# A change to a kernel

A Trainium2 kernel in raw Bass. Each change is traced through the code before it is run; then its result is given, and at the end why.

## The inputs

From the reference program:

~~~python
D_MODEL = 1024
BATCH = 1
SEQ = 256
DEPTH = 2
MIX_WIDTH = D_MODEL
ATT_WIDTH = MIX_WIDTH // 2
FOURIER_WIDTH = MIX_WIDTH - ATT_WIDTH
N_HEADS = 8
HEAD_DIM = ATT_WIDTH // (2 * N_HEADS)
V_HEAD_DIM = 2 * HEAD_DIM
N_FGROUPS = 4
FGROUP_DIM = FOURIER_WIDTH // N_FGROUPS
IN_COLS = 3 * ATT_WIDTH + FOURIER_WIDTH
D_FF = ((8 * D_MODEL + 3 * 256 - 1) // (3 * 256)) * 256
Q_BLOCK = 128
LN_EPS = 1e-5
SUBLN_EPS = 1e-5
ALPHA = (2.0 * DEPTH) ** 0.25
BETA = (8.0 * DEPTH) ** -0.25
LAMBDA_STD = 0.1
DEPTH_2 = 1
N_ATTN_HEADS = 8
HEAD_DIM_2 = 64
ATTN_WIDTH = N_ATTN_HEADS * HEAD_DIM_2
N_CONV_GROUPS = 8
CONV_GROUP_DIM = 64
CONV_WIDTH = N_CONV_GROUPS * CONV_GROUP_DIM
CONV_KSIZE = 3
D_FF_2 = 2816
N_SUBLAYERS = 3
N_MOD = 3
EPS = 1e-6
FFN_RES_WEIGHT = 0.5
MIX_IN_WIDTH = 3 * CONV_WIDTH + 3 * ATTN_WIDTH + 2 * D_MODEL
_drawn_inputs = setup_inputs
def setup_inputs(seed=0):
    out = dict(first_inputs(seed))
    for name, value in second_inputs(seed + 1).items():
        if name != "x":
            out[name + "_2"] = value
    return out
def setup_inputs(seed=0):
    import zlib
    import numpy as np
    out = dict(_drawn_inputs(seed))
    spreads = {}
    factors = {'ln_in_g': 4.515,
     'ln_in_b': 3.253,
     'lam_params': 4.548,
     'subln_g': 8.0,
     'b_f': 8.0,
     'ln1_g': 3.511,
     'ln1_b': 3.409,
     'ln2_g': 3.604,
     'ln2_b': 3.498,
     'norm1_g_2': 8.0,
     'norm2_g_2': 7.262,
     'b_merge_2': 8.0,
     'norm3_g_2': 64.0,
     'final_g_2': 7.961,
     'w_attn_out_2': 3.144}
    for name, (base, spread) in spreads.items():
        noise = np.random.default_rng([zlib.crc32(name.encode()), seed]).standard_normal(out[name].shape)
        drawn = base * np.exp(spread * noise) if base else spread * noise
        out[name] = __import__('jax').numpy.asarray(drawn.astype(out[name].dtype))
    for name, factor in factors.items():
        out[name] = (out[name] * factor).astype(out[name].dtype)
    return out
~~~

## The kernel

This version passes the check below. Parts that the changes do not touch are left out, as marked.

~~~python
import math
from contextlib import ExitStack
import numpy as np
import concourse.bass as bass
from concourse import mybir
F32 = mybir.dt.float32
F32R = mybir.dt.float32r
ALU = mybir.AluOpType
ACT = mybir.ActivationFunctionType
AX_X = mybir.AxisListType.X
P = 128
S = 256
D = 1024
KT = D // P
DEPTH = 2
# ... lines 16 to 18 left out
VD = 64
GROUPS = 4
# ... lines 21 to 23 left out
CH = 2048
# ... lines 25 to 31 left out
SHIFT_SCALE = 2 * KT
HALF = 512
ALPHA = (2.0 * DEPTH) ** 0.25
# ... lines 35 to 39 left out
LNI_G, LNI_B, C_COL, B_ADA, NORM_G, B_MERGE, CONV_W = 0, 8, 16, 24, 96, 120, 136
# ... lines 41 to 45 left out
COS = S // 2 + 1
HUGE = 3.0e38
V0, V1, Q0, K0, Q1, K1, U0, U1, O0, G0 = 0, 1, 2, 3, 4, 5, 6, 7, 8, 12
def fused_blocks(nc, x, stream, ada, w_f, layer_params, common_params, rows, consts32, out):
    with ExitStack() as ctx:
        def sb(name, shape, dt=F32):
            return ctx.enter_context(nc.sbuf_tensor(name, shape, dt))
        def sem(name):
            return ctx.enter_context(nc.semaphore(name))
# ... lines 55 to 76 left out
        small = sb("small", [P, 224])
# ... lines 78 to 83 left out
        def view(n, **dims):
            at = used[0]
            used[0] += n
            assert used[0] <= WORK
            return work[:, at:at + n]
        gate_act = view(2 * S)
        hidden = view(2 * S)
        ffn_end = used[0]
        used[0] = ffn_end
        qT = view(4 * S).rearrange("p (k n) -> p k n", k=4)
        kT = view(4 * S).rearrange("p (k n) -> p k n", k=4)
        used[0] += D
        attn_end = used[0]
        used[0] = attn_end + KT * ADA_COLS
        gate_rest = view(2 * S)
        up_sum = view(2 * S)
        used[0] = attn_end
        u_s = view(GROUPS * S).rearrange("p (g n) -> p g n", g=GROUPS)
        heads_at = used[0]
        spectrum = view(2 * GROUPS * P).rearrange("p (f n) -> p f n", f=2)
        y_full = view(2 * S).rearrange("p (b n) -> p b n", b=2)
        used[0] = heads_at
        probs = view(3 * 4 * S).rearrange("p (b c m n) -> p b c m n", b=3, c=2, m=2)
        gate_sums = work[:, used[0]:used[0] + D]
        on_s = view(2 * 2 * S).rearrange("p (f m n) -> p f m n", f=2, m=2)
        lam_prod = view(2 * HD)
        v_at = used[0]
# ... lines 111 to 117 stand in the diff
        ada_raw = work[:, attn_end:attn_end + KT * ADA_COLS].rearrange("p (k n) -> p k n", k=KT)
        used[0] = attn_end
        gate_b = view(4 * S).rearrange("p (k n) -> p k n", k=4)
        gate_c = view(4 * S).rearrange("p (k n) -> p k n", k=4)
        branch = work[:, attn_end:attn_end + KT * S].rearrange("p (k n) -> p k n", k=KT)
        vpad = view(4 * (S + 2)).rearrange("p (k n) -> p k n", k=4)
        conv_y = view(4 * S).rearrange("p (k n) -> p k n", k=4)
# ... lines 125 to 128 left out
        soft = [view(384), view(384), view(384)]
        soft_hi = [buf[:, :, :].rearrange("p k n -> p (k n)")[:, 0:384] for buf in (hid_hi, hid_hi2)]
        soft_lo = [buf[:, :, :].rearrange("p k n -> p (k n)")[:, 0:384] for buf in (hid_lo, hid_lo2)]
        log_a = view(4 * 384).rearrange("p (b n) -> p b n", b=4)
# ... lines 133 to 137 left out
        dft_cos, dft_sin = c32[:, DFT_S:DFT_S + COS], c32[:, DFT_S + COS:DFT_S + S]
# ... lines 139 to 141 left out
        neg_max = small[:, 0:12].rearrange("p (b c m) -> p b c m", b=3, c=2)
        inv_sums, ratios = small[:, 12:14], small[:, 14:16]
        lam_sum, lam_exp, neg_lam, subg = small[:, 16:18], small[:, 18:20], small[:, 20:21], small[:, 21:22]
        head_eps, head_var, head_rstd = (small[:, a:a + 16].rearrange("p (f a) -> p f a", f=2) for a in (24, 40, 56))
        head_ms = small[:, 72:88].rearrange("p (f a) -> p f a", f=2)
        sums = small[:, 160:192].rearrange("p (h c m) -> p h c m", h=HEADS, c=2)
        bn = small[:, 88:112].rearrange("p (b s) -> p b s", b=4)
        moments = small[:, 112:116].rearrange("p (m a) -> p m a", m=2)
        spread = small[:, 116:118]
# ... lines 151 to 156 stand in the diff
        banks = ctx.enter_context(nc.psum_tensor("bank", [P, 8, 512], F32))
        B = [banks[:, i, :] for i in range(8)]
        GATE, UP = banks[:, 0:2, :], banks[:, 2:4, :]
        RES = B[4:8]
        SCORES = B[4:8]
        XT = B[2:6]
# ... lines 163 to 168 left out
        chunk_done = sem("chunk_done")
# ... lines 170 to 198 left out
        bn_done = sem("bn_done")
        moments_ready = sem("moments_ready")
        squares_done = sem("squares_done")
        spread_ready = sem("spread_ready")
        left_done = sem("left_done")
        left_gated = sem("left_gated")
# ... lines 205 to 210 stand in the diff
        offset_ready = sem("offset_ready")
        first_z_ready = sem("first_z_ready")
        y_ready = sem("y_ready")
# ... lines 214 to 254 left out
        folded_ready = sem("folded_ready")
        first_done = sem("first_done")
        y_bias_ready = sem("y_bias_ready")
        spectrum_done = sem("spectrum_done")
# ... lines 259 to 264 stand in the diff
        z_done = sem("z_done")
        soft_step = sem("soft_step")
        soft_raw = sem("soft_raw")
        tri_ready = sem("tri_ready")
# ... lines 269 to 295 left out
        def back(n):
            return n if n < 2 * DEPTH else n - 1
        def half_of(n, m):
            return 2 * n + m if n not in (4, 5) else 4 + n + 2 * m
# ... lines 300 to 306 stand in the diff
        def landed(t, j):
            return 16 * (t + (j // SLOTS + 1))
        MIX_T = (DEPTH * LAYER_CHUNKS + 3 * FT) // SLOTS
        FFN1_T = DEPTH * LAYER_CHUNKS // SLOTS
# ... lines 311 to 314 left out
        def _(sp):
            for b in range(4):
                sp.dma_start(h[:, b // 2, b % 2 * HALF:(b % 2 + 1) * HALF],
                             x[b // 2 * P:(b // 2 + 1) * P, b % 2 * HALF:(b % 2 + 1) * HALF]).then_inc(x_landed[b], 16)
# ... lines 319 to 334 left out
            for b in range(4):
                sp.wait_ge(out_ready, b + 1)
                sp.dma_start(out[b // 2 * P:(b // 2 + 1) * P, b % 2 * HALF:(b % 2 + 1) * HALF],
                             z[:, b // 2, b % 2 * HALF:(b % 2 + 1) * HALF]).then_inc(stored, 16)
            sp.wait_ge(stored, 64)
        @block.gpsimd
        def _(pool):
# ... lines 342 to 346 left out
            def load_gain_rows(n):
                for a in range(2):
                    pool.dma_start(gain_rows[:, a, :], rows[LN_ROWS + 2 * n + a:LN_ROWS + 2 * n + a + 1, :]
                                   .broadcast_to([P, D])).then_inc(gain_rows_landed, 16)
            def residual_stream(n, chunks):
                pool.wait_ge(gain_rows_landed, 32 * n + 32)
                pool.wait_ge(x_ready, 8 * n + 8)
                pool.wait_ge(lo_ready, chunks)
                pool.wait_ge(z_ready, Z_MADE[n + 1])
                pool.wait_ge(first_z_ready, 2 * n + 2)
                for b in range(4):
                    cols = slice(b % 2 * HALF, (b % 2 + 1) * HALF)
                    nc.gpsimd.tensor_tensor(h[:, b // 2, cols], z[:, b // 2, cols], gain_rows[:, 0, cols], ALU.mult)\
                        .then_inc(h_scaled, 1)
                for b in range(4):
                    cols = slice(b % 2 * HALF, (b % 2 + 1) * HALF)
# ... lines 363 to 386 left out
            for l in range(DEPTH):
                residual_stream(2 * l, 3 * LT * l + (4 if l > 0 else 3))
                if l == 0:
                    for i in range(3):
                        pool.dma_start(gate_rows[:, i, :], rows[GATE_ROWS + i:GATE_ROWS + i + 1, :]
                                       .broadcast_to([P, D])).then_inc(gate_rows_landed, 16)
# ... lines 393 to 410 left out
        def _(pe):
# ... lines 412 to 420 left out
            def projection(t, j, bank, xh, xl, ks=range(KT), order=tuple(range(KT)), natural=False, before=None):
# ... lines 422 to 424 left out
                for i in ks:
# ... lines 426 to 428 left out
                    for n in range(2):
                        cols = slice(n * P, (n + 1) * P)
# ... lines 431 to 436 left out
                if ks[-1] == KT - 1:
                    last.then_inc(chunk_done, 1)
# ... lines 439 to 447 left out
            def split_projection(t, j, pair):
                pe.wait_ge(lo_ready, 3 * t + (j + 1))
                wh, wl = chunk(w_hi, j % SLOTS, KT), chunk(w_lo, j % SLOTS, KT)
                for k in range(KT):
                    for n in range(2):
                        cols = slice(n * P, (n + 1) * P)
# ... lines 454 to 457 left out
                last.then_inc(chunk_done, 1)
# ... lines 459 to 520 left out
            def to_residual(t, j, source, first, before=lambda k: None, rows=range(2), banks=range(4), stop=False,
# ... lines 522 to 525 left out
                for i in rows:
                    k = tiles[i]
                    before(k)
                    for b in banks:
                        cols = slice(b % 2 * HALF + part.start, b % 2 * HALF + part.stop)
                        tokens = slice(b // 2 * P, (b // 2 + 1) * P)
# ... lines 532 to 581 left out
            def last_downs(n, t, j, step):
# ... lines 583 to 587 left out
                last_to_residual(n, t, j, ((hid_hi, hid_lo, (0, 1)), (hid_hi2, hid_lo2, (0, 1))), between=between,
                                 spare=B[0] if n in HALVED else None)
# ... lines 590 to 611 left out
            def sum_gates(f, pair, free=lambda c: None):
                for c in range(2):
                    free(c)
                    at = SHIFT_SCALE * P + c * HALF
# ... lines 616 to 639 left out
            for l in range(DEPTH):
# ... lines 641 to 652 left out
                def transpose_a(h):
                    bank = B[3] if h < 4 else B[0]
# ... lines 655 to 662 left out
                def values(h):
                    pe.wait_ge(aT_ready, 8 * l + (h + 1))
                    bank = B[2 + h // 4]
                    for m in range(2):
                        at = m * S + h % 4 * VD
# ... lines 668 to 683 left out
                def fourier_features(f):
                    pe.wait_ge(folded_ready, 4 * l + 2 * f + 2)
                    for g in (2 * f, 2 * f + 1):
                        for c in range(2):
                            at = (2 * (g % 2) + c) * P
# ... lines 689 to 692 left out
                def fourier_tokens(f):
                    pe.wait_ge(spectrum_kept, 2 * l + f + 1)
                    bank = B[2] if f == 0 else B[0]
                    if f == 0:
                        pe.wait_ge(y_bias_ready, l + 1)
                    for g in range(2):
                        for table, c, n in ((dft_cos, 0, COS), (dft_sin, 1, S - COS)):
                            at, of = g * S + c * COS, (2 * g + c) * P
# ... lines 701 to 710 left out
                def mixed_tile(k):
                    if k >= 4:
                        pe.wait_ge(mix_f_ready, 4 * l + (k - 3))
                    else:
                        pe.wait_ge(mix_a_ready, 2 * l + (k // 2 + 1))
                def mixed_row(i, tile, banks=range(4)):
                    to_residual(t, O0 + i, (mix_hi, mix_lo, (tile - tile % 2, tile - tile % 2 + 1)), i == 0,
                                mixed_tile, rows=(tile % 2,), banks=banks,
# ... lines 719 to 778 left out
                for g in range(GROUPS):
                    first_token(g)
                fourier_features(0)
                fourier_features(1)
                mixed_row(1, 2)
                fourier_tokens(0)
# ... lines 785 to 795 stand in the diff
                else:
                    pe.wait_ge(tables_kept, 4)
                ffn(t, G0, l, 2 * l + 1, True)
            sum_gates(1, B[0:2], lambda c: pe.wait_ge(gate_ready, FT * DEPTH))
# ... lines 800 to 809 left out
            def z_scores(p):
                if p >= 1:
                    pe.wait_ge(capped, 2 * p)
                for i, (cols, keys) in enumerate(((slice(0, S), 0), (slice(S, S + P), P))):
                    for u in range(2):
                        r = u * VD
                        q, k = qT[r:r + VD, p, :], kT[r:r + VD, p, :]
                        last = nc.tensor.matmul(B[2 + u][:, cols], k[:, keys:keys + P], q[:, keys:S], start=i == 0,
# ... lines 818 to 820 left out
            def remainders(h):
# ... lines 822 to 826 left out
                bank = B[4 + h % 2]
# ... lines 828 to 833 left out
            def values2(p):
                if p >= 2:
                    pe.wait_ge(o2_ready, p - 1)
                bank = B[6 + p % 2]
# ... lines 838 to 856 left out
            for j in range(6, 13):
                bank = B[j % 2]
# ... lines 859 to 888 left out
            def out_projection(j, banks, xh, xl, first_tile, ready):
                pe.wait_ge(lo_ready, 3 * t + (j + 1))
                wh, wl = chunk(w_hi, (j) % SLOTS, 4), chunk(w_lo, (j) % SLOTS, 4)
                for k in range(4):
                    ready(k)
                    for n in range(4):
                        cols = slice(n * P, (n + 1) * P)
# ... lines 896 to 898 left out
                last.then_inc(chunk_done, 1)
# ... lines 900 to 915 left out
        def _(act):
            def split(t, j, first=False):
                act.wait_ge(raw_landed[j % SLOTS], landed(t, j))
                if not first:
                    act.wait_ge(chunk_done, 3 * t + (j - 2))
                nc.scalar.activation(w_hi[j % SLOTS][:, :], raw[j % SLOTS][:, :], ACT.Copy).then_inc(hi_ready, 1)
            def split_half(t, j, half):
                cols = slice(half * (CH // 2), (half + 1) * (CH // 2))
                if half == 0:
                    act.wait_ge(raw_landed[j % SLOTS], landed(t, j))
                    act.wait_ge(chunk_done, 3 * t + (j - 2))
# ... lines 927 to 929 left out
            def input_full(n, gain, shift, ks=range(KT)):
                for k in ks:
                    act.wait_ge(transposed, 4 * back(n) + k // 2 + 1)
                    source = XT[k // 2][:, k % 2 * S:(k % 2 + 1) * S]
# ... lines 934 to 941 left out
                    if k >= CASTS:
                        act.wait_ge(x_full_ready, 7 * back(n) + k)
                        nc.scalar.activation(x_hi[:, k, :], x_full[:, k % 4, :], ACT.Copy).then_inc(last_hi_ready, 1)
            def first_scaled(n):
# ... lines 946 to 949 left out
                for b in range(2):
                    cols = slice(b * HALF, (b + 1) * HALF)
# ... lines 952 to 960 left out
            def sums_of_squares(n, banks=range(4)):
                for b in banks:
                    cols = slice(b % 2 * HALF, (b % 2 + 1) * HALF)
                    if b == 3 and n in HALVED:
                        act.wait_ge(left_summed, HALVED.index(n) + 1)
                        nc.scalar.activation(z[:, 1, HALF:HALF + S], h[:, 1, HALF:HALF + S], ACT.Square,
                                             scale=D ** -0.5, accum_out=left_square).then_inc(left_squared, 1)
                        cols = slice(HALF + S, D)
# ... lines 969 to 974 left out
            def ffn(t, j, f, final=False):
                def gate_rest_out(t, j):
                    act.wait_ge(chunk_done, 3 * t + (j + 1))
# ... lines 978 to 983 left out
                def up_rest_out(t, j, n):
                    act.wait_ge(chunk_done, 3 * t + (j + 2))
# ... lines 986 to 992 left out
                def step(t, j, n):
# ... lines 994 to 998 left out
                    act.wait_ge(chunk_done, 3 * t + (j + 3))
# ... lines 1000 to 1008 left out
                act.wait_ge(chunk_done, 3 * t + (j + 2))
# ... lines 1010 to 1018 left out
                act.wait_ge(chunk_done, 3 * t + (j + 5))
# ... lines 1020 to 1031 left out
            def keep_shift_rows(f):
                act.wait_ge(shifts_reduced, QUARTERS * (f + 1))
                nc.scalar.activation(shift_rows, SHIFTS, ACT.Copy).then_inc(shift_rows_kept, 1)
# ... lines 1035 to 1048 left out
            def first_quarter(q):
                cols = slice(q * (CH // 4), (q + 1) * (CH // 4))
# ... lines 1051 to 1059 left out
            for l in range(DEPTH):
                t = LT * l
                def keep_tokens(j, out):
                    act.wait_ge(chunk_done, 3 * t + (j + 1))
                    for m in range(2):
                        nc.scalar.activation(out[:, m, :], B[m][:, :], ACT.Copy).then_inc(proj_evac, 1)
                def keep_fourier(j):
                    f = j - U0
                    act.wait_ge(chunk_done, 3 * t + (j + 1))
                    nc.scalar.activation(u_s[:, 2 * f:2 * f + 2, :], B[1][:, :].rearrange("p (g n) -> p g n", g=2),
                                         ACT.Copy).then_inc(proj_evac, 1)
                def keep_query(j):
                    act.wait_ge(chunk_done, 3 * t + (j + 1))
                    for n in range(2):
                        k, bank = (n, B[2]) if j == Q0 else (n + 2, B[0])
# ... lines 1075 to 1077 left out
                def keep_key(j):
                    act.wait_ge(chunk_done, 3 * t + (j + 1))
                    half, bank = (0, B[3]) if j == K0 else (1, B[0])
# ... lines 1081 to 1083 left out
                def keep_tables(l, pair):
                    for c in range(2):
                        act.wait_ge(tables_done, 2 * l + c + 1)
                        nc.scalar.activation(tables[:, c, :], pair[c][:, :], ACT.Copy).then_inc(tables_kept, 1)
                def exps(h, maps=range(2)):
                    for c in maps:
                        act.wait_ge(biased, 16 * l + 2 * h + c + 1)
                        for m in range(2):
                            p = probs[:, h % 3, c, m, :]
                            last = nc.scalar.activation(p, p, ACT.Exp, bias=neg_max[:, h % 3, c, m:m + 1], scale=-1.0,
                                                        accum_out=sums[:, h, c, m:m + 1])
                        last.then_inc(probs_ready, 1)
                def keep_aT(h):
                    bank = B[3] if h < 4 else B[0]
# ... lines 1098 to 1100 left out
                    nc.scalar.activation(aT_s[:, h % 2, :, :].rearrange("p k n -> p (k n)"), bank[:, :], ACT.Copy)\
                        .then_inc(aT_ready, 1)
                def keep_spectrum(f):
                    act.wait_ge(spectrum_done, 2 * l + f + 1)
# ... lines 1105 to 1114 stand in the diff
                def head_squares(f):
                    act.wait_ge(o_done, 8 * l + 4 * f + 4)
                    nc.scalar.activation(on_s[:, f, :, :].rearrange("p m n -> p (m n)"), B[2 + f][:, :], ACT.Square)\
                        .then_inc(osq_done, 1)
                def mix_attention(f):
                    act.wait_ge(onT_done, 2 * l + (f + 1))
                    nc.scalar.activation(mix_hi[:, 2 * f:2 * f + 2, :],
                                         B[2 + f][:, :].rearrange("p (e n) -> p e n", e=2), ACT.Copy,
# ... lines 1123 to 1183 left out
                split(t, 10)
                mix_attention(1)
                keep_spectrum(0)
# ... lines 1187 to 1195 stand in the diff
                first_scaled(2 * l + 1)
                split(t, 13)
                if l > 0:
# ... lines 1199 to 1223 left out
            for j in range(6):
                act.wait_ge(chunk_done, 3 * t + j + 1)
                if j < 2:
                    if j == 1:
                        for m in range(2):
                            nc.scalar.activation(v_mix[:, m, :], B[m][:, :], ACT.Copy).then_inc(proj_evac, 1)
# ... lines 1230 to 1235 left out
                nc.scalar.activation(out, QK_PAIRS[j][:, :, S:2 * S], ACT.Copy, scale=scale).then_inc(proj_evac, 1)
                split(t, j + 3)
            def log1p_exp(h):
# ... lines 1239 to 1246 left out
                nc.scalar.activation(buf, buf, ACT.Ln, bias=1.0).then_inc(soft_step, 1)
            def soft_round(h):
# ... lines 1249 to 1251 left out
                nc.scalar.activation(soft_hi[h % 2], soft[h % 3], ACT.Copy).then_inc(soft_hi_ready, 1)
# ... lines 1253 to 1255 left out
            def heads_hi(p):
                act.wait_ge(o2_done, 2 * p + 2)
                nc.scalar.activation(mix_hi[:, p, :], B[6 + p % 2][:, 0:S], ACT.Copy).then_inc(o2_hi, 1)
            def conv_round(n):
                act.wait_ge(conv_step, 4 * n + 4)
                nc.scalar.activation(mix_hi[:, 4 + n, :], conv_y[:, n, :], ACT.Copy).then_inc(conv_hi, 1)
            nc.scalar.preload_act_table_set("natural_log_exp_and_others")
            for c in range(7):
# ... lines 1264 to 1269 left out
                if c < 4:
                    act.wait_ge(chunk_done, 3 * t + j + 1)
# ... lines 1272 to 1284 left out
            for j in range(12, 20):
                tiles = (sig_a, sig_b)[(j - 12) // 4][:, 2 * (j % 4):2 * (j % 4) + 2, :]
                act.wait_ge(chunk_done, 3 * t + j + 1)
                nc.scalar.activation(tiles, PAIRS[(j - 11) % 4][:, :, S:2 * S], ACT.Copy).then_inc(gate_half_kept, 1)
                split(t, j + 3)
                act.wait_ge(gate_half_summed, j - 11)
                for n in range(2):
                    at = B_MERGE + 8 * ((j - 12) // 4) + 2 * (j % 4) + n
# ... lines 1293 to 1319 left out
        def _(dve):
            def split(t, j):
                dve.wait_ge(hi_ready, 3 * t + (j + 1))
                nc.vector.tensor_tensor(w_lo[j % SLOTS][:, :], raw[j % SLOTS][:, :],
                                        w_hi[j % SLOTS][:, :].bitcast(F32), ALU.subtract).then_inc(lo_ready, 1)
            def split_part(t, j, first, end):
                cols = slice(first * (CH // 4), end * (CH // 4))
                dve.wait_ge(hi_ready, 3 * t + (j + 1))
                last = nc.vector.tensor_tensor(w_lo[j % SLOTS][:, cols], raw[j % SLOTS][:, cols],
                                               w_hi[j % SLOTS][:, cols].bitcast(F32), ALU.subtract)
                if end == 4:
                    last.then_inc(lo_ready, 1)
            def tile_of(buffer, b):
# ... lines 1333 to 1338 stand in the diff
                else:
# ... lines 1340 to 1358 stand in the diff
                    layer_stats(n, b)
                    if b == 2 and n < 2 * DEPTH:
                        first_offset(n)
            def first_offset(n):
                dve.wait_ge(inv_root_ready, 2 * n + 1)
                nc.vector.scalar_tensor_tensor(offset, moments[:, 0, 0:1], -1.0, inv_root[:, 0:1], ALU.mult, ALU.mult)\
                    .then_inc(offset_ready, 1)
            def layer_scaled(n):
                dve.wait_ge(inv_root_ready, 2 * n + 2)
# ... lines 1368 to 1374 stand in the diff
                halves = n in HALVED
                at = HALVED.index(n) if halves else 0
# ... lines 1377 to 1383 stand in the diff
                    gated_left(RES[3][:, 0:S], 1, left_added)
                for b in range(4):
                    cols = slice(b % 2 * HALF, (b % 2 + 1) * HALF)
                    if b == 3 and halves:
                        dve.wait_ge(left_done, at + 1)
                        dve.wait_ge(left_added, at + 1)
                        gated_left(B[1 if n == 7 else 0][:, 0:S], 2, left_summed)
                        if n < 8:
                            rms_scaled(n, 0, (0,))
                        cols = RIGHT
                    bank_summed(n, b, chunks)
                    nc.vector.scalar_tensor_tensor(z[:, b // 2, cols], RES[b][:, HALF - (cols.stop - cols.start):HALF],
                                                   factor, gate_rows[:, i, cols], ALU.mult, ALU.mult).then_inc(gated, 1)
                    dve.wait_ge(gated, 4 * i + b + 1)
                    nc.vector.tensor_tensor(h[:, b // 2, cols], h[:, b // 2, cols], z[:, b // 2, cols], ALU.add)\
                        .then_inc(summed, 1)
                    if b == 2:
                        sum_of_squares(n, 0)
# ... lines 1402 to 1412 stand in the diff
                    return
                dve.wait_ge(squares_done, 4 * (n - 5) + 2 * m + 2)
                nc.vector.tensor_scalar(spread[:, m:m + 1], squares[:, 2 * m:2 * m + 1], squares[:, 2 * m + 1:2 * m + 2],
                                        RMS_EPS, ALU.add, ALU.add).then_inc(spread_ready, 1)
            def rms_scaled(n, m, banks=range(4)):
                dve.wait_ge(inv_root_ready, half_of(n, m) + 1)
                for b, start, stop in LAST_Z if m == 1 else ((0, 0, HALF), (1, 0, HALF)):
                    if b not in banks:
                        continue
                    nc.vector.tensor_scalar(piece_of(z, b, start, stop), piece_of(h, b, start, stop),
                                            inv_root[:, m:m + 1], None, ALU.mult).then_inc(z_ready, 1)
            def rms_norm(n, t, j):
                if n == 5:
                    split_part(t, j, 0, 1)
                else:
                    rms_scaled(n, 0, (1,) if n in HALVED else (0, 1))
# ... lines 1429 to 1440 left out
            def input_split(n, ks):
                for k in ks:
# ... lines 1443 to 1448 left out
                    nc.vector.tensor_tensor(x_lo[:, k, :], x_full[:, k % 4, :], x_hi[:, k, :].bitcast(F32),
                                            ALU.subtract).then_inc(x_ready, 1)
# ... lines 1451 to 1453 left out
            def keep_shifts(f):
                dve.wait_ge(shifts_turned, f + 1)
                nc.vector.tensor_tensor(mods[:, MODS * f:MODS * f + SHIFT_SCALE].rearrange("p (g c) -> p g c", g=QUARTERS),
                                        SHIFTS.rearrange("p (c g r) -> p g c r", g=QUARTERS, r=HD)[:, :, :, 0],
                                        cp[:, B_ADA + MODS * f:B_ADA + MODS * f + SHIFT_SCALE]
                                        .rearrange("p (g c) -> p g c", g=QUARTERS), ALU.add).then_inc(ada_kept, 1)
# ... lines 1460 to 1470 left out
            def ffn(t, j, f, with_ada, final=False):
                def gate_summed(n):
                    dve.wait_ge(gate_rest_kept, n + 1)
                    rest = gate_rest.rearrange("p (a n) -> p a n", a=2)
                    nc.vector.tensor_tensor(rest, GATE[:, :, 0:S], rest, ALU.add).then_inc(gate_ready, 1)
                def after_up(n, first=False):
                    dve.wait_ge(up_rest_kept, n + 1)
                    rest = up_sum.rearrange("p (a n) -> p a n", a=2)
                    nc.vector.tensor_tensor(rest, UP[:, :, 0:S], rest, ALU.add).then_inc(up_ready, 1)
# ... lines 1480 to 1483 left out
                    nc.vector.tensor_tensor(hidden, gate_act, up_sum, ALU.mult).then_inc(hidden_ready, 1)
# ... lines 1485 to 1490 left out
                def ada_tile(i):
# ... lines 1492 to 1494 left out
                    nc.vector.tensor_scalar(acc, ada_raw[:, 0, :], c_act[:, 0:1], None, ALU.mult).then_inc(ada_step, 1)
                    for k in range(1, KT):
                        dve.wait_ge(ada_step, KT * a + k)
                        nc.vector.scalar_tensor_tensor(acc, ada_raw[:, k, :], c_act[:, k:k + 1], acc, ALU.mult,
                                                       ALU.add).then_inc(ada_step, 1)
                def step(t, j, n, i):
# ... lines 1501 to 1504 left out
                    dve.wait_ge(chunk_done, 3 * t + (j + 3))
# ... lines 1506 to 1520 left out
                dve.wait_ge(chunk_done, 3 * t + (j + 5))
# ... lines 1522 to 1545 left out
            for l in range(DEPTH):
                t = LT * l
                layer_scaled(2 * l)
                if l == 0:
# ... lines 1550 to 1553 left out
                    nc.vector.tensor_tensor(w_lo[0][:, 0:CH // 2], raw[0][:, 0:CH // 2],
                                            w_hi[0][:, 0:CH // 2].bitcast(F32), ALU.subtract).then_inc(first_half_lo, 1)
                    dve.wait_ge(hi_ready, 1)
                    nc.vector.tensor_tensor(w_lo[0][:, CH // 2:], raw[0][:, CH // 2:],
                                            w_hi[0][:, CH // 2:].bitcast(F32), ALU.subtract).then_inc(lo_ready, 1)
# ... lines 1559 to 1589 left out
                def combine(h):
# ... lines 1591 to 1593 left out
                    nc.vector.scalar_tensor_tensor(ratios, sums[:, h, 0, :], neg_lam, inv_sums, ALU.mult, ALU.mult)\
                        .then_inc(ratios_ready, 1)
                    dve.wait_ge(ratios_ready, 8 * l + h + 1)
                    for m in range(2):
                        nc.vector.scalar_tensor_tensor(probs[:, h % 3, 0, m, :], probs[:, h % 3, 1, m, :],
                                                       ratios[:, m:m + 1], probs[:, h % 3, 0, m, :], ALU.mult,
                                                       ALU.add).then_inc(a_ready, 1)
                def fold(f):
                    g = slice(2 * f, 2 * f + 2)
                    dve.wait_ge(proj_evac, 8 * l + 7 + f)
                    dve.wait_ge(o_done, 8 * l + 8)
                    for c, op in ((0, ALU.add), (1, ALU.subtract)):
                        nc.vector.tensor_tensor(folded[:, c, g, :], u_s[:, g, 1:P + 1], u_s[:, g, S - 1:P - 1:-1], op)\
                            .then_inc(folded_ready, 1)
                def bias_columns():
                    dve.wait_ge(first_done, l + 1)
# ... lines 1610 to 1627 stand in the diff
                    nc.vector.tensor_tensor(mix_lo[:, 4 + g, :], y_full[:, g % 2, :], mix_hi[:, 4 + g, :].bitcast(F32),
                                            ALU.subtract).then_inc(mix_f_ready, 1)
                def head_variance(f):
                    at = 4 * l + 2 * f
                    s0 = sums[:, 4 * f:4 * f + 4, 0, :].rearrange("p h m -> p m h")
                    eps = head_eps[:, f, :].rearrange("p (m h) -> p m h", m=2)
                    nc.vector.scalar_tensor_tensor(eps, s0, VD * SUBLN_EPS, s0, ALU.mult, ALU.mult)\
# ... lines 1635 to 1638 left out
                    dve.wait_ge(head_step, at + 2)
                    nc.vector.tensor_tensor(head_var[:, f, :], head_ms[:, f, :], head_eps[:, f, :], ALU.add)\
                        .then_inc(head_var_ready, 1)
                def head_scaled(f):
                    dve.wait_ge(head_rstd_ready, 2 * l + f + 1)
                    nc.vector.tensor_tensor(on_s[:, f, :, :].rearrange("p m (h n) -> p (m h) n", n=VD),
                                            B[2 + f][:, :].rearrange("p (a n) -> p a n", n=VD),
                                            head_rstd[:, f, :].unsqueeze(2).broadcast_to([P, 8, VD]), ALU.mult)\
                        .then_inc(on_ready, 1)
                def mix_attention(f):
                    dve.wait_ge(mix_a_hi, 2 * l + (f + 1))
                    nc.vector.scalar_tensor_tensor(mix_lo[:, 2 * f:2 * f + 2, :],
                                                   B[2 + f][:, :].rearrange("p (e n) -> p e n", e=2), subg,
                                                   mix_hi[:, 2 * f:2 * f + 2, :].bitcast(F32), ALU.mult,
                                                   ALU.subtract).then_inc(mix_a_ready, 1)
                dve.wait_ge(lam_exp_ready, l + 1)
                nc.vector.tensor_scalar(neg_lam, lam_exp[:, 1:2], lam_exp[:, 0:1], lp[l][:, LAM_INIT:LAM_INIT + 1],
                                        ALU.subtract, ALU.subtract).then_inc(neg_lam_ready, 1)
# ... lines 1657 to 1710 left out
            def last_rows(m):
                for b in (2 * m, 2 * m + 1):
                    nc.vector.scalar_tensor_tensor(tile_of(z, b), tile_of(h, b), moments[:, m, 0:1],
                                                   gain_rows[:, 0, b % 2 * HALF:(b % 2 + 1) * HALF], ALU.subtract,
                                                   ALU.mult).then_inc(y_ready, 1)
                dve.wait_ge(inv_root_ready, half_of(4, m) + 1)
                for b in (2 * m, 2 * m + 1):
                    dve.wait_ge(y_ready, b + 1)
                    nc.vector.scalar_tensor_tensor(tile_of(h, b), tile_of(z, b), inv_root[:, m:m + 1],
                                                   gain_rows[:, 1, b % 2 * HALF:(b % 2 + 1) * HALF], ALU.mult,
                                                   ALU.add).then_inc(h_ready, 1)
# ... lines 1722 to 1768 left out
            def softplus(h):
# ... lines 1770 to 1772 left out
                nc.vector.scalar_tensor_tensor(soft[h % 3], log_a[:, h % 4, :], 0.0, remain[:, h % 2, :], ALU.max,
                                               ALU.add).then_inc(soft_raw, 1)
            def log_sigmoid(h):
                nc.vector.scalar_tensor_tensor(log_a[:, h % 4, :], log_a[:, h % 4, :], 0.0, remain[:, h % 2, :],
                                               ALU.min, ALU.subtract).then_inc(log_sig_ready, 1)
# ... lines 1778 to 1781 left out
            def subtract_remainder(h):
                dve.wait_ge(rem_done, h + 1)
                dve.wait_ge(log_sig_ready, h + 1)
                nc.vector.tensor_tensor(log_a[:, h % 4, :], log_a[:, h % 4, :], B[4 + h % 2][:, 0:384],
                                        ALU.subtract).then_inc(log_a_ready, 1)
# ... lines 1787 to 1922 left out
def kernel(**inputs):
# ... lines 1924 to 1926 left out
    chunks = []
# ... lines 1928 to 1948 left out
        for at, v in ((LN1_G, a["ln1_g"][l]), (LN1_B, a["ln1_b"][l]), (LN2_G, a["ln2_g"][l]),
                      (LN2_B, a["ln2_b"][l]), (B_F, a["b_f"][l])):
# ... lines 1951 to 1979 left out
~~~

## The check

Each version is built for the chip and then run in the instruction-level simulator with its race detector on. The run must end, and the outputs must be finite and agree with the reference within bounds. A version can fail by a data race, a semaphore race, a deadlock, NaN or inf, wrong values, a read of memory that it has not written, or a refusal by the build. The simulator fills memory that was never written with NaN and refuses most reads of bytes that still belong to an earlier tile.

## Change 1, to the kernel above

~~~diff
--- before.py
+++ after.py
@@ -111,7 +111,6 @@
         v_s = view(2 * ATT).rearrange("p (m n) -> p m n", m=2)
         used[0] = v_at
         folded = view(2 * GROUPS * P).rearrange("p (c g n) -> p c g n", c=2, g=GROUPS)
-        cosines = view(GROUPS * COS).rearrange("p (g n) -> p g n", g=GROUPS)
         aT_s = work[:, 0:4 * S].rearrange("p (b k n) -> p b k n", b=2, k=2)
         shift_rows = hidden
         ada_acc = work[:, ffn_end:ffn_end + ADA_STEPS * ADA_COLS]
@@ -151,6 +150,7 @@
         inv_root = small[:, 118:120]
         neg_half = small[:, 192:200]
         squares = small[:, 124:128]
+        bn_halves = small[:, 200:218].rearrange("p (b s) -> p b s", b=3)
         left_square, partial = small[:, 129:130], small[:, 130:131]
         y_bias = small[:, 132:136]
         offset = small[:, 128:129]
@@ -205,6 +205,7 @@
         left_added = sem("left_added")
         left_summed = sem("left_summed")
         left_squared = sem("left_squared")
+        left_measured = sem("left_measured")
         partial_ready = sem("partial_ready")
         neg_half_ready = sem("neg_half_ready")
         inv_root_ready = sem("inv_root_ready")
@@ -259,6 +260,7 @@
         spectrum_kept = sem("spectrum_kept")
         y_done = sem("y_done")
         cosines_kept = sem("cosines_kept")
+        mirrored = sem("mirrored")
         y_full_ready = sem("y_full_ready")
         mix_f_hi = sem("mix_f_hi")
         mix_f_ready = sem("mix_f_ready")
@@ -300,7 +302,7 @@
         FIRST_Z = {0: 0, 1: 1, 2: 2, 3: 3, 5: 4}
         Z_MADE = {0: 0, 1: 3, 2: 6, 3: 9, 4: 12, 5: 12, 6: 15, 7: 20}
         LAST_Z = ((2, 0, S), (2, S, HALF), (3, 0, HALF))
-        HALVED = (6, 7, 8)
+        HALVED = (1, 2, 3, 6, 7, 8)
         CASTS = KT - 2
         QUARTERS = P // HD
         assert SHIFT_SCALE == QUARTERS * (HALF // P)
@@ -785,11 +787,12 @@
                 fourier_tokens(1)
                 mixed_row(1, 3)
                 last_to_residual(2 * l + 1, t, O0 + 2, ((mix_hi, mix_lo, (4, 5)), (mix_hi, mix_lo, (6, 7))),
-                                 mixed_tile)
+                                 mixed_tile, spare=B[3])
                 if l > 0:
                     sum_gates(l - 1, B[0:2])
                 else:
                     fourier_tables(1, B[0:2])
+                pe.wait_ge(left_summed, 2 * l + 1)
                 transposes(2 * l + 1)
                 if l > 0:
                     pe.wait_ge(gate_sums_kept, 2 * l)
@@ -1105,10 +1108,13 @@
                     nc.scalar.activation(spectrum[:, f, :], B[f][:, :], ACT.Copy).then_inc(spectrum_kept, 1)
                 def keep_cosines(f):
                     act.wait_ge(y_done, 2 * l + f + 1)
+                    act.wait_ge(y_bias_ready, l + 1)
                     bank = B[2] if f == 0 else B[0]
-                    nc.scalar.activation(cosines[:, 2 * f:2 * f + 2, :],
-                                         bank[:, :].rearrange("p (g n) -> p g n", g=2)[:, :, 0:COS], ACT.Copy)\
-                        .then_inc(cosines_kept, 1)
+                    for g in (2 * f, 2 * f + 1):
+                        if g >= 2:
+                            act.wait_ge(mix_f_ready, 4 * l + g - 1)
+                        nc.scalar.activation(y_full[:, g % 2, 0:COS], bank[:, g % 2 * S:g % 2 * S + COS], ACT.Identity,
+                                             bias=y_bias[:, g:g + 1]).then_inc(cosines_kept, 1)
                 def mix_fourier(g):
                     act.wait_ge(y_full_ready, 4 * l + (g + 1))
                     nc.scalar.activation(mix_hi[:, 4 + g, :], y_full[:, g % 2, :], ACT.Copy).then_inc(mix_f_hi, 1)
@@ -1187,9 +1193,9 @@
                 keep_spectrum(1)
                 split(t, 11)
                 keep_cosines(0)
-                keep_cosines(1)
                 mix_fourier(0)
                 mix_fourier(1)
+                keep_cosines(1)
                 split(t, 12)
                 mix_fourier(2)
                 mix_fourier(3)
@@ -1333,6 +1339,7 @@
                 return buffer[:, b // 2, b % 2 * HALF:(b % 2 + 1) * HALF]
             def piece_of(buffer, b, start, stop):
                 return buffer[:, b // 2, b % 2 * HALF + start:b % 2 * HALF + stop]
+            LEFT, RIGHT = slice(HALF, HALF + S), slice(HALF + S, D)
             def bank_summed(n, b, chunks):
                 if b == 3:
                     dve.wait_ge(chunk_done, chunks)
@@ -1340,19 +1347,42 @@
                     dve.wait_ge(res_bank, 3 * (n - 1 if n < 5 else n - 2) + b + 1)
             def layer_stats(n, b):
                 m = b // 2
-                nc.vector.bn_stats(bn[:, b, :], tile_of(h, b)).then_inc(bn_done, 1)
+                if n in HALVED and m == 1:
+                    groups = bn_halves
+                    out, source = (groups[:, 0, :], tile_of(h, 2)) if b == 2 else (groups[:, 2, :], h[:, 1, RIGHT])
+                else:
+                    groups = bn[:, 2 * m:2 * m + 2, :]
+                    out, source = groups[:, b % 2, :], tile_of(h, b)
+                nc.vector.bn_stats(out, source).then_inc(bn_done, 1)
                 if b % 2 == 1:
                     dve.wait_ge(bn_done, 4 * n + b + 1)
-                    nc.vector.bn_aggr(moments[:, m, :], bn[:, 2 * m:2 * m + 2, :].rearrange("p a s -> p (a s)"))\
-                        .then_inc(moments_ready, 1)
+                    if n in HALVED and m == 1:
+                        dve.wait_ge(left_measured, HALVED.index(n) + 1)
+                    nc.vector.bn_aggr(moments[:, m, :], groups.rearrange("p a s -> p (a s)")).then_inc(moments_ready, 1)
                     dve.wait_ge(moments_ready, 2 * n + m + 1)
                     nc.vector.tensor_scalar(spread[:, m:m + 1], moments[:, m, 1:2], LN_EPS, None, ALU.add)\
                         .then_inc(spread_ready, 1)
             def layer_residual(n, chunks, banks=range(4), between=lambda: None):
                 dve.wait_ge(h_ready, 4 * n)
+                halves = n in HALVED
+                at = HALVED.index(n) if halves else 0
+                if halves:
+                    dve.wait_ge(chunk_done, chunks - 2)
+                    nc.vector.scalar_tensor_tensor(h[:, 1, LEFT], h[:, 1, LEFT], ALPHA, RES[3][:, 0:S], ALU.mult,
+                                                   ALU.add).then_inc(left_added, 1)
                 for b in banks:
+                    tokens, cols = b // 2, slice(b % 2 * HALF, (b % 2 + 1) * HALF)
+                    if b == 3 and halves:
+                        dve.wait_ge(left_done, at + 1)
+                        dve.wait_ge(left_added, at + 1)
+                        nc.vector.tensor_tensor(h[:, 1, LEFT], h[:, 1, LEFT], (B[0] if n == 2 else B[3])[:, 0:S], ALU.add)\
+                            .then_inc(left_summed, 1)
+                        dve.wait_ge(left_summed, at + 1)
+                        nc.vector.bn_stats(bn_halves[:, 1, :], h[:, 1, LEFT]).then_inc(left_measured, 1)
+                        cols = RIGHT
                     bank_summed(n, b, chunks)
-                    nc.vector.scalar_tensor_tensor(tile_of(h, b), tile_of(h, b), ALPHA, RES[b][:, :], ALU.mult,
+                    nc.vector.scalar_tensor_tensor(h[:, tokens, cols], h[:, tokens, cols], ALPHA,
+                                                   RES[b][:, HALF - (cols.stop - cols.start):HALF], ALU.mult,
                                                    ALU.add).then_inc(summed, 1)
                     between()
                     dve.wait_ge(summed, 4 * (n - 1) + b + 1)
@@ -1368,7 +1398,6 @@
                 for b, start, stop in LAST_Z:
                     nc.vector.tensor_scalar(piece_of(z, b, start, stop), piece_of(h, b, start, stop), moments[:, 1, 0:1],
                                             inv_root[:, 1:2], ALU.subtract, ALU.mult).then_inc(z_ready, 1)
-            LEFT, RIGHT = slice(HALF, HALF + S), slice(HALF + S, D)
             def gated_residual(n, chunks):
                 i = n - 6
                 factor = 1.0 if i == 1 else 0.5
@@ -1377,7 +1406,7 @@
                 def gated_left(source, step, done):
                     nc.vector.scalar_tensor_tensor(z[:, 1, LEFT], source, factor, gate_rows[:, i, LEFT], ALU.mult,
                                                    ALU.mult).then_inc(left_gated, 1)
-                    dve.wait_ge(left_gated, 2 * at + step)
+                    dve.wait_ge(left_gated, 2 * (n - 6) + step)
                     nc.vector.tensor_tensor(h[:, 1, LEFT], h[:, 1, LEFT], z[:, 1, LEFT], ALU.add).then_inc(done, 1)
                 if halves:
                     dve.wait_ge(chunk_done, chunks - 2)
@@ -1402,11 +1431,11 @@
             def sum_of_squares(n, m):
                 if m == 1 and n in HALVED:
                     at = HALVED.index(n)
-                    dve.wait_ge(left_squared, at + 1)
+                    dve.wait_ge(left_squared, n - 5)
                     dve.wait_ge(squares_done, 4 * (n - 5) + 3)
                     nc.vector.scalar_tensor_tensor(partial, squares[:, 2:3], RMS_EPS, left_square, ALU.add, ALU.add)\
                         .then_inc(partial_ready, 1)
-                    dve.wait_ge(partial_ready, at + 1)
+                    dve.wait_ge(partial_ready, n - 5)
                     dve.wait_ge(squares_done, 4 * (n - 5) + 4)
                     nc.vector.tensor_scalar(spread[:, 1:2], partial, squares[:, 3:4], None, ALU.add)\
                         .then_inc(spread_ready, 1)
@@ -1610,18 +1639,13 @@
                     nc.vector.scalar_tensor_tensor(y_bias, B[2][:, 0:GROUPS], S ** -0.5, lp[l][:, B_F:B_F + GROUPS],
                                                    ALU.mult, ALU.add).then_inc(y_bias_ready, 1)
                 def unfold(g):
-                    bank, at = B[2] if g < 2 else B[0], g % 2 * S
-                    y, bias = y_full[:, g % 2, :], y_bias[:, g:g + 1]
-                    dve.wait_ge(cosines_kept, 2 * l + g // 2 + 1)
-                    if g >= 2:
-                        dve.wait_ge(mix_f_ready, 4 * l + g - 1)
-                    dve.wait_ge(y_bias_ready, l + 1)
-                    nc.vector.tensor_scalar(y[:, 0:COS:P], cosines[:, g, 0:COS:P], bias, None, ALU.add)
-                    sines = at + COS
-                    nc.vector.scalar_tensor_tensor(y[:, 1:P], cosines[:, g, 1:P], bias,
-                                                   bank[:, sines:sines + P - 1], ALU.add, ALU.add)
-                    nc.vector.scalar_tensor_tensor(y[:, COS:S], cosines[:, g, P - 1:0:-1], bias,
-                                                   bank[:, sines + P - 2:sines - 1:-1], ALU.add, ALU.subtract)\
+                    bank, sines = B[2] if g < 2 else B[0], g % 2 * S + COS
+                    y = y_full[:, g % 2, :]
+                    dve.wait_ge(cosines_kept, 4 * l + g // 2 * 2 + 2)
+                    nc.vector.tensor_tensor(y[:, COS:S], y[:, P - 1:0:-1], bank[:, sines + P - 2:sines - 1:-1],
+                                            ALU.subtract).then_inc(mirrored, 1)
+                    dve.wait_ge(mirrored, 4 * l + g + 1)
+                    nc.vector.tensor_tensor(y[:, 1:P], y[:, 1:P], bank[:, sines:sines + P - 1], ALU.add)\
                         .then_inc(y_full_ready, 1)
                 def mix_fourier(g):
                     dve.wait_ge(mix_f_hi, 4 * l + (g + 1))
~~~

### Trace

1. The hunks, in order.
- The `cosines` view is removed.
- `bn_halves = small[:, 200:218]` is added, 3 groups of 6.
- Semaphores `left_measured` and `mirrored` are added.
- `HALVED` grows from (6, 7, 8) to (1, 2, 3, 6, 7, 8).
- PE: `last_to_residual(2 * l + 1, ...)` gets `spare=B[3]`, and `pe.wait_ge(left_summed, 2 * l + 1)` stands before `transposes(2 * l + 1)`.
- ACT: `keep_cosines` writes biased cosines into `y_full[:, g % 2, 0:COS]`, one instruction per g, and `keep_cosines(1)` moves behind `mix_fourier(1)`.
- DVE: `LEFT, RIGHT` move up. `layer_stats` gets a three-group form. `layer_residual` gets an early left part.
- DVE: `left_gated`, `left_squared` and `partial_ready` waits count by n.
- DVE: `unfold` becomes two `tensor_tensor` operations.

2. Space. The `cosines` view was the last before `used[0] = attn_end`, so its removal moves nothing printed. `bn_halves` ends at 218 of 224 columns, and the printed neighbours are `sums` 160:192 and `neg_half` 192:200. Lines 139 to 141 are left out, so a hidden user of 200:218 cannot be excluded; the printed ones do not overlap.

3. Indices after `HALVED` grows. Index + 1 is 1, 2, 3 for n = 1, 2, 3 and 4, 5, 6 for n = 6, 7, 8. `left_added` and `left_summed` increment once for each of these n, in `layer_residual` or in `gated_residual`, so `at + 1` fits. ACT waits `left_summed, HALVED.index(n) + 1`, which also becomes 4, 5, 6. `left_gated` increments only for n >= 6, twice each: `2 * (n - 6) + step` gives 1, 2, then 3, 4, then 5, 6. `left_squared` and `partial_ready` increment once per n >= 6, and `n - 5` gives 1, 2, 3. The counts agree.

4. Left arithmetic at n = 1. DVE waits `h_ready` 4 and `chunk_done, chunks - 2`, then forms ALPHA*h + `RES[3][:, 0:S]`. At b = 3 it waits `left_done` 1 and `left_added` 1 and adds `B[3][:, 0:S]`. RIGHT takes `RES[3][:, 256:512]`, since HALF - 256 = 256. Each column gets ALPHA once and every chunk once. Would a call split by `banks` run the early part twice? The calls are left out. `last_rows(m)` concerns n = 4, which is not in `HALVED`, and that is the natural place for a split.

5. Bank B[7]: DVE reads it after `chunks - 2` while PE works on the last two chunks. The Trainium skill's PSUM page states that two engines in one bank and quadrant collide even at disjoint columns. PE must therefore hold its B[7] matmuls until `left_added`. Those lines of `last_to_residual` are left out. The gated path rests on the same handshake, and its spare parameter already exists; nothing printed contradicts it.

6. Spare B[3] for n = 1, 3. Earlier readers are `mix_attention(1)` on ACT and DVE. DVE's increments `mix_a_ready` to 2l + 2 after waiting for ACT's `mix_a_hi`. PE runs `mixed_row(1, 2)`, whose `mixed_tile(2)` waits for exactly 2l + 2, before `last_to_residual`. Fourier work uses B[0], B[1] and B[2]. The next PE writer of B[3] is `transposes`, as XT is B[2:6]. The new wait asks 1 at l = 0 and 3 at l = 1; n = 2 supplies the second increment, so 3 is n = 3's. This closes B[3].

7. Spare B[0] for n = 2. `last_downs` passes `B[0] if n in HALVED`, and DVE reads `B[0] if n == 2 else B[3]`. After it come transposes in B[2:6]. The next layer's projections into B[0] need x tiles made from those transposes, which need z tiles that DVE makes later in its own stream. The `between` work inside `last_downs` is left out; n = 6 and 8 take the same spare through it.

8. Could the new PE wait deadlock? DVE reaches `left_summed` after banks 0 to 2, including `first_offset`, which needs `inv_root_ready` from ACT's `first_scaled`. That needs DVE statistics of banks 0 and 1 only. PE has already issued all residual matmuls and `left_done`, so no printed edge returns to the waiting PE.

9. Statistics. For n = 1, groups are `tile_of(h, 2)` (512 elements), LEFT (256) and RIGHT (256). `bn_done` still rises four times per n, since LEFT uses `left_measured`; 4n + 4 at b = 3 holds. `left_measured` asks 1, 2, 3. Eighteen contiguous values enter `bn_aggr`. The groups have unequal counts; the Trainium skill does not say how the aggregate weights them. Six values per group leave room for two count, mean and spread triples, which fits weighting by count. Overwriting `bn_halves` at n + 1 follows the wait on `moments_ready`.

10. Unfold values. COS = 129. ACT writes y[0:129] = cosine + bias. DVE writes y[129:256], 127 elements, from y[127..1] minus sines[126..0]; this is the old third expression. After `mirrored` 4l + g + 1 it adds sines[0:127] to y[1:128], the old second expression. y[0] and y[128] keep cosine + bias, the old first one. The mirrored read precedes the in-place add and is waited for. Each operation has one PSUM input.

11. ACT side. `Identity` with a pointer bias is ordinary, and the Trainium skill's ScalarE page lists identity among the fillers in every table set. ACT waits `y_done` and `y_bias_ready`, replacing the wait removed from DVE. `cosines_kept` now rises four times per layer; unfold asks 4l + 2 for g = 0, 1 and 4l + 4 for g = 2, 3. So ACT has left B[2] or B[0] before DVE reads it. ACT on B[0] beside DVE on B[2] is different banks.

12. Reuse of `y_full`. For g = 2 ACT waits `mix_f_ready` 4l + 1, for g = 3 it waits 4l + 2; DVE's `mix_fourier` gave these after its own wait for `mix_f_hi`, so both readers are finished. `y_full` also overlies `probs`. `fold` waits `o_done, 8 * l + 8` before `folded_ready`, which leads through `spectrum_done` and `y_done` to the ACT write. Ordered.

13. Is there a cycle in the new order? ACT runs cosines(0), mix 0, mix 1, cosines(1). `unfold(2)` needs `cosines_kept` 4l + 4, hence DVE `mix_fourier(1)`. If DVE ran unfold(2) before mix_fourier(1), it would hang. The DVE calls are left out. The order unfold 0, 1, mix 0, 1, unfold 2, 3 satisfies it, and the ACT reordering matches that pairing. No printed line shows the bad order.

14. Weighing. No printed fault is found. The riskiest new access is the ACT write into `y_full`, closed by `act.wait_ge(mix_f_ready, 4 * l + g - 1)`; B[3] is closed by the new `left_summed` wait. Residual risks are the hidden DVE order (hang) and the hidden B[7] handshake (race). The forecast is that the version passes.

Verdict before the run: it passes the check (chance of passing: 77 in 100).

### Result

The version passed the check.

## Why change 1 passed

A near version deadlocked:

~~~text
DeadlockException: Deadlock detected!
simulate(): machine quiescent with 56 timeline(s) still parked — deadlock:
  core 0 I-152: parked on SemWait { wait: SyncWait { sync_type: semaphore, id: 141, ant_name: Some("spread_ready"), wait_mode: sem_ge_imm, wait_value: Some(3), wait_reg: None }, receive_overhead_ns: 35 }
  core 0 I-5064: parked on SemWait { wait: SyncWait { sync_type: semaphore, id: 205, ant_name: Some("mix_f_ready"), wait_mode: sem_ge_imm, wait_value: Some(1), wait_reg: None }, receive_overhead_ns: 8 }
[cut]
~~~

From that version to this one:

~~~diff
--- before.py
+++ after.py
@@ -1194,7 +1194,7 @@
                 split(t, 11)
                 keep_cosines(0)
-                keep_cosines(1)
                 mix_fourier(0)
                 mix_fourier(1)
+                keep_cosines(1)
                 split(t, 12)
                 mix_fourier(2)
~~~

The place most likely to break is the ping-pong over `y_full[:, g % 2, :]`. `keep_cosines(1)` now writes tiles that `mix_fourier(0)` and `mix_fourier(1)` read, so it waits `mix_f_ready` for `4 * l + g - 1`: 1 and 2 at l = 0. DVE raises that semaphore in `mix_fourier(g)`, after `mix_f_hi` `4 * l + (g + 1)`, which only ACT's `mix_fourier(g)` raises. The rule is in the code: on ACT's in-order stream, `mix_fourier(0)` and `mix_fourier(1)` must stand before `keep_cosines(1)`. This version places them so.

The near version differs only there. ACT meets the wait for 1 before issuing `mix_fourier(0)`, DVE waits for `mix_f_hi` 1, and neither moves. The message shows I-5064 parked on `mix_f_ready` 1. It names no engine, and PE's `mixed_tile(4)` also waits for 1, so I-5064 is likely one of these two; both stall through the same cycle. I-152 on `spread_ready` 3, the n = 1, m = 0 statistics (2 * 1 + 1), is likely downstream: the residual of n = 1 never finishes.

The old kernel kept cosines in a separate `cosines` buffer, so ACT's `keep_cosines(1)` had no `mix_f_ready` wait.

The trace in hindsight. The forecast was right. Steps 12 and 13 decided it: step 12 recounts the waits as 4l + 1 and 4l + 2, and step 13 tests the new ACT order and ties it to "ACT runs cosines(0), mix 0, mix 1, cosines(1)". One attribution in step 8 is doubtful: it takes `inv_root_ready` from ACT's `first_scaled`. In the near version ACT stops in `keep_cosines(1)`, before `first_scaled(1)`, so I-152, parked on `spread_ready` 3, is on another engine, and that engine likely raises `inv_root_ready`. The step's conclusion does not depend on which engine it is. Step 13 spends its question on DVE's order and does not spell out that the old ACT order would itself hang, which the near version shows. Steps 5, 7 and 13 rest on left-out lines (the B[7] hold, the reuse of B[0], DVE's calls), as does step 2 in part; step 9's weighting is a guess. The pass settles these for the simulator: no race, no hang, values within bounds. It settles nothing about the chip.

To carry over. When a change lets one engine write straight into a double-buffered tile that used to be filled from a separate buffer, follow the new reuse wait back to its increment, and check that every instruction of the waiting engine on that path is issued before the wait.
